# A change to a kernel

A Trainium2 kernel in Tile for eight cores. Each change is traced through the code before it is run; then its result is given, and at the end why.

## The inputs

From the reference program:

~~~python
D_MODEL = 1024
BATCH = 1
SEQ = 1024
DEPTH = 2
N_META = 16
N_MIXERS = 2
N_A_LAYERS = (DEPTH + 1) // 2
N_B_LAYERS = DEPTH // 2
SC_WIDTH = 3
D_RNN = 1280
RG_BLOCKS = 10
RG_BLOCK_DIM = D_RNN // RG_BLOCKS
RG_CONV_WIDTH = 4
RG_C = 8.0
D_FF = 2816
FFN_CONV_WIDTH = 3
RMS_EPS = 1e-6
kernel_name = "hybrid_shortconv_rglru_convffn"
_first_inputs = setup_float32
_narrow_inputs = setup_float32
~~~

The reference program's inputs, by name, type and shape, before any split over the cores:

~~~text
x: bfloat16 [1, 1024, 1024]
meta_tokens: bfloat16 [16, 1024]
norm_mix_g: bfloat16 [2, 1024]
norm_ffn_g: bfloat16 [2, 1024]
final_norm_g: bfloat16 [1024]
sc_w_in: bfloat16 [1, 1024, 3072]
sc_conv_w: bfloat16 [1, 3, 1024]
sc_w_out: bfloat16 [1, 1024, 1024]
rg_w_in: bfloat16 [1, 1024, 2560]
rg_conv_w: bfloat16 [1, 4, 1280]
rg_conv_b: bfloat16 [1, 1280]
rg_w_gate_a: bfloat16 [1, 10, 128, 128]
rg_b_gate_a: bfloat16 [1, 1280]
rg_w_gate_x: bfloat16 [1, 10, 128, 128]
rg_b_gate_x: bfloat16 [1, 1280]
rg_lambda: bfloat16 [1, 1280]
rg_w_out: bfloat16 [1, 1280, 1024]
ffn_w_up: bfloat16 [2, 1024, 5632]
ffn_conv_w: bfloat16 [2, 3, 5632]
ffn_w_down: bfloat16 [2, 2816, 1024]
~~~

## The kernel

This version passes the check below. Parts that the changes do not touch are left out, as marked.

~~~python
import numpy as np
import concourse.bass as bass
from concourse import mybir
from concourse.libnrt import (
    PhysicalAddress,
    get_dma_mask_from_physical,
    logical_to_physical_core_id,
)
from concourse.kernels.custom_comms.operand import DstId, remote_transfer
from concourse.masks import make_identity
BF = mybir.dt.bfloat16
F32 = mybir.dt.float32
I32 = mybir.dt.int32
ACTF = mybir.ActivationFunctionType
OP = mybir.AluOpType
GROUPS = [list(range(8))]
EPS = 1e-6
NT = 272
CH = ((0, 144), (144, 272))
def input_shard_spec():
    return {
        "sc_conv_w": (None, None, "hbm"),
# ... lines 23 to 33 left out
def kernel(tc, ins, outs):
    nc = tc.nc
    x, meta, out = ins["x"], ins["meta_tokens"], outs[0]
    V, S, P, T = nc.vector, nc.scalar, nc.gpsimd, nc.tensor
# ... lines 38 to 55 left out
    with const as cp, wpool as wp, apool as ap, tpool as tp, psum as pp:
        def ps_up(name="pu"):
            return pp.tile([128, 512], F32, tag="up", bufs=5, name=name)
        def ps_dn(name="pd"):
            return pp.tile([128, 512], F32, tag="dn", bufs=2, name=name)
        def ps_st(name="pst"):
            return pp.tile([128, 512], F32, tag="st", bufs=1, name=name)
        recent = []
        def wload(dst, src, after=None):
            inst = nc.sync.dma_start(out=dst, in_=src)
            for dep in ([after] if after is not None else []) + recent[-4:-3]:
                tc.add_manual_dep(
                    inst.ins,
                    dep.ins.name,
                    mybir.DependencyInfo(mybir.DependencyClass.Sync, mybir.DependencyReason.DATA),
                    reason="bounded dma queue",
                )
            recent.append(inst)
        rows = 256
        xt = [ap.tile([128, 1024], BF, tag="o", bufs=2, name=f"x{c}") for c in range(2)]
        mt = ap.tile([32, 1024], BF, tag="hbf", bufs=1, name="mt")
        ctab = cp.tile([128, 20], F32, name="ctab")
        mrow = cp.tile([16, 128], BF, name="mrow")
        prow = cp.tile([68, 128], BF, name="prow")
        frow = [cp.tile([66, 256], BF, name=f"frow{l}") for l in range(2)]
        gfin = cp.tile([128, 1024], BF, name="gfin")
# ... lines 82 to 98 left out
        scin = [wp.tile([128, 8, 3, 256], BF, tag=f"W0_{q}", name=f"scin{q}") for q in range(2)]
# ... lines 100 to 115 left out
        scout = wp.tile([128, 4, 1024], BF, tag="S", name="scout")
# ... lines 117 to 121 left out
        def load_up(l):
            tiles = []
            for q in range(6):
                w = 256 if q < 5 else 128
                t = wp.tile([128, 8, 2, 256], BF, tag="up", bufs=6, name=f"up{l}_{q}")
                for i in range(2):
                    for k in range(2):
# ... lines 129 to 131 left out
                        )
                tiles.append(t)
            return tiles
        def load_dn(l, after=None):
            ts = [wp.tile([128, 6, 1024], BF, tag=f"dn_{q}", name=f"dn{l}_{q}") for q in range(2)]
            for f in range(11):
                wload(ts[f // 6][:, f % 6, :], dn_d[l][:, f, :], after if f == 0 else None)
            return ts
        up0 = load_up(0)
        nc.sync.dma_start(
            out=gfin[:], in_=ins["final_norm_g"][:].unsqueeze(0).broadcast_to([128, 1024])
        )
        dn0 = load_dn(0)
        E = mybir.EngineType
        order = tc.manual_schedule(engines={E.PE, E.DVE, E.Activation, E.Pool})
        order.__enter__()
        ident = cp.tile([128, 128], BF, name="ident")
        make_identity(nc, ident[:])
        ones = cp.tile([128, 128], BF, name="ones")
        onec = cp.tile([128, 1], BF, name="onec")
        half = cp.tile([128, 128], BF, name="half")
        V.memset(ones[:], 1.0)
        V.memset(onec[:], 1.0 / 1024.0)
        V.tensor_scalar(out=half[:], in0=ident[:], scalar1=0.5, scalar2=None, op0=OP.mult)
        e0 = cp.tile([32, 16], BF, name="e0")
        recv = [[cp.tile([128, 8, CH[c][1] - CH[c][0]], BF, name=f"recv{s}_{c}") for c in range(2)] for s in range(2)]
        frecv = [cp.tile([128, 512], BF, name=f"frecv{q}") for q in range(4)]
        ag = cp.tile([128, 8, 10], F32, name="ag")
        for f in frecv:
            P.memset(f[:], 0.0)
        hT = cp.tile([128, 8, NT], BF, name="hT")
        pr = cp.tile([128, 84], F32, name="pr")
        cf = cp.tile([128, 5], F32, name="cf")
        hb = cp.tile([128, 10], F32, name="hb")
        G_MIX, G_FFN, SCW, RGW, RGB, BA, BX, LAM = 0, 16, 32, 44, 64, 69, 74, 79
        pend = []
        fw = [cp.tile([128, 6, 11], F32, name=f"fwsel{l}") for l in range(2)]
        def col(i):
            return pr[:, i : i + 1]
        def x_chunk(c, nm):
            s, e = CH[c]
            o = 16 if c == 0 else 0
            for kk in range(4):
                ps = ps_up("px")
                v = ps[:].rearrange("p (i n) -> p i n", i=2)
                for i in range(2):
                    ks = slice((2 * kk + i) * 128, (2 * kk + i) * 128 + 128)
                    T.matmul(v[:, i, o : o + 128], xt[c][:, ks], ident[:], start=i == 0, stop=c == 1 and i == 1)
                    if c == 0:
                        T.matmul(v[:, i, 0:16], mt[:, ks], e0[:], start=False, stop=i == 1)
                (S.copy if c else V.tensor_copy)(hT[:, 2 * kk : 2 * kk + 2, s:e], v[:, :, 0 : e - s])
                S.activation(nm.sq[:, 2 * kk : 2 * kk + 2, : e - s], v[:, :, 0 : e - s], ACTF.Square)
        def mix_params():
            ps = ps_st("ppm")
            T.matmul(ps[:, 0:16], mrow[:], ident[:16, :16], start=True, stop=True)
            V.tensor_copy(out=pr[:, 0:16], in_=ps[:, 0:16])
        def params():
            ps = ps_dn("ppr")
            T.matmul(ps[:, 0:68], prow[:], ident[:68, :68], start=True, stop=True)
            V.tensor_copy(out=pr[:, 16:84], in_=ps[:, 0:68])
        def ffn_params(l):
            full = cp.tile([128, 132], F32, name=f"fwfull{l}")
            fv = full[:].rearrange("p (q s) -> p q s", s=2)
            ps = ps_dn("pfw")
            for s in range(2):
                T.matmul(ps[:, 66 * s : 66 * s + 66], frow[l][:, s * 128 : s * 128 + 128], ident[:66, :66], start=s == 0, stop=s == 1)
            V.tensor_copy(out=fv, in_=ps[:, 0:132].rearrange("p (s q) -> p q s", s=2))
            sel = fw[l]
            f4 = full[:].rearrange("p (a b j) -> p a b j", b=2, j=11)
            V.tensor_tensor(out=sel[:], in0=f4[:, :, 1, :], in1=f4[:, :, 0, :], op=OP.subtract)
            V.scalar_tensor_tensor(
                out=sel[:], in0=sel[:], scalar=ctab[:, 16:17], in1=f4[:, :, 0, :], op0=OP.mult, op1=OP.add
            )
        sp = cp.tile([128, 5], F32, name="sp")
        def decay_logs():
            S.activation(sp[:], pr[:, LAM : LAM + 5], ACTF.Abs)
            S.activation(sp[:], sp[:], ACTF.Exp, scale=-1.0)
            S.activation(sp[:], sp[:], ACTF.Ln, bias=1.0)
        def decay_params():
            V.tensor_scalar(out=cf[:], in0=pr[:, LAM : LAM + 5], scalar1=-1.0, scalar2=0.0, op0=OP.mult, op1=OP.max)
            V.tensor_scalar(out=hb[:], in0=pr[:, BA : BA + 10], scalar1=0.5, scalar2=None, op0=OP.mult)
            V.tensor_tensor(out=cf[:], in0=cf[:], in1=sp[:], op=OP.add)
            V.tensor_scalar(out=cf[:], in0=cf[:], scalar1=-4.0, scalar2=None, op0=OP.mult)
        def rsqrt_newton(dst, src, n, src2=None):
            xe = tp.tile([128, 2], F32, tag="nx", bufs=2, name="nx")[:, :n]
            t = tp.tile([128, 2], F32, tag="nt", bufs=2, name="nt")[:, :n]
            if src2 is None:
                pend.append(lambda: V.tensor_scalar(out=xe, in0=src, scalar1=EPS, scalar2=None, op0=OP.add))
            else:
                pend.append(lambda: V.scalar_tensor_tensor(out=xe, in0=src, scalar=EPS * 1024.0, in1=src2, op0=OP.add, op1=OP.add))
            pend.append(lambda: V.tensor_scalar(
                out=t.bitcast(I32), in0=xe.bitcast(I32), scalar1=1, scalar2=None, op0=OP.logical_shift_right
            ))
            pend.append(lambda: V.tensor_scalar(
                out=dst.bitcast(I32), in0=t.bitcast(I32), scalar1=-1.0, scalar2=float(0x5F3759DF),
                op0=OP.mult, op1=OP.add,
            ))
            for c3 in (3.0, 12.0):
                if n == 1:
                    pend.append(lambda: V.tensor_scalar(out=t, in0=xe, scalar1=dst, scalar2=dst, op0=OP.mult, op1=OP.mult))
                else:
                    pend.append(lambda: V.tensor_tensor(out=t, in0=dst, in1=dst, op=OP.mult))
                    pend.append(lambda: V.tensor_tensor(out=t, in0=t, in1=xe, op=OP.mult))
                pend.append(lambda c3=c3: V.scalar_tensor_tensor(out=dst, in0=t, scalar=-c3, in1=dst, op0=OP.add, op1=OP.mult))
        def step():
            if pend:
                pend.pop(0)()
        def flush():
            while pend:
                step()
        halo = [None]
        spare = cp.tile([128, 1], F32, name="spare")
        class Norm:
            def __init__(self, c, hal, gcol):
                self.c, self.hal, self.gcol = c, hal, gcol
                self.m = CH[c][1] - CH[c][0]
                self.o = hal
                self.n = self.m + self.o
            def new_squares(self):
                self.sq = ap.tile([128, 8, 144], BF, tag="sq", bufs=1, name="sq")
            def squares(self):
                s, e = CH[self.c]
                n = self.m
                self.new_squares()
                for i in range(2):
                    self.sq_inst = S.activation(self.sq[:, 4 * i : 4 * i + 4, :n], hT[:, 4 * i : 4 * i + 4, s:e], ACTF.Square)
            def scaled(self):
                s, e = CH[self.c]
                self.hg = ap.tile([128, 8, 144], BF, tag="hg", bufs=1, name="hg")
                for k in range(8):
                    P.tensor_scalar(
                        out=self.hg[:, k, : self.m], in0=hT[:, k, s:e], scalar1=col(self.gcol + k), scalar2=1.0,
                        op0=OP.mult, op1=OP.mult,
                    )
            def stats(self):
                c, n, sq = self.c, self.m, self.sq
                st = self.st = ps_st()
                nr = 1 if c else 2
                for k in range(8):
                    T.matmul(st[:, 0:1], sq[:, k, n - 128 : n], onec[:], start=k == 0, stop=k == 7)
# ... lines 272 to 274 left out
                r = tp.tile([128, 2], F32, tag="rstd", bufs=2, name="rstd")
                rsqrt_newton(r[:, :nr], st[:, :nr], nr)
                dg = self.dg = tp.tile([128, 144], BF, tag="dg", bufs=2, name="dg")
                pend.append(lambda: V.tensor_scalar(out=dg[:, n - 128 : n], in0=ident[:], scalar1=r[:, 0:1], scalar2=0.0625, op0=OP.mult, op1=OP.mult))
                if c == 0:
                    pend.append(lambda: V.tensor_scalar(out=dg[:, 0:16], in0=ident[:, 0:16], scalar1=r[:, 1:2], scalar2=0.0625, op0=OP.mult, op1=OP.mult))
            def apply(self):
                c, n, o, hal = self.c, self.m, self.o, self.hal
                flush()
                hn = self.hn = ap.tile([128, 8, 148], BF, tag="hn", bufs=2, name="hn")
                T.matmul(self.st[:, 16 : 16 + n], ones[:], self.dg[:, :n], start=True, stop=True)
                rb = tp.tile([128, 144], BF, tag="rb", bufs=2, name="rb")
                S.copy(rb[:, :n], self.st[:, 16 : 16 + n])
                if c:
                    P.tensor_copy(out=hn[:, :, 0:hal], in_=halo[0][:, :, 0:hal])
                else:
                    P.memset(hn[:, :, 0:hal], 0.0)
                for i in range(2):
                    V.tensor_tensor(
                        out=hn[:, 4 * i : 4 * i + 4, o : o + n], in0=self.hg[:, 4 * i : 4 * i + 4, :n],
                        in1=rb[:, :n].unsqueeze(1).broadcast_to([128, 4, n]), op=OP.mult,
                    )
                if c == 0:
                    halo[0] = tp.tile([128, 8, 4], BF, tag="halo", bufs=2, name="halo")
                    P.tensor_copy(out=halo[0][:, :, 0:hal], in_=hn[:, :, 144 : 144 + hal])
            def all(self):
                self.squares()
                self.scaled()
                self.stats()
                self.apply()
        def center(src, n, w, bias=None):
            hal = len(w) - 1
            acc = tp.tile([128, 144], F32, tag="cacc", bufs=6, name="cacc")
            if bias is None:
                S.activation(acc[:, : n - hal], src[:, hal:n], ACTF.Copy, scale=w[hal])
            else:
                S.activation(acc[:, : n - hal], src[:, hal:n], ACTF.Identity, scale=w[hal], bias=bias)
            return acc
        def tap(dst, acc, src, n, w, sft):
            hal = len(w) - 1
            m = n - hal
            V.scalar_tensor_tensor(
                out=dst[:, :m], in0=src[:, hal - sft : n - sft], scalar=w[hal - sft], in1=acc[:, :m], op0=OP.mult, op1=OP.add
            )
            step()
        def send(cc, sem, src, dst):
            for arm in tc.SwitchCoreId([mybir.EngineType.Pool], n=128):
# ... lines 322 to 334 left out
            cc.wait_inc(sem, 16, acquire=[dst])
        def residual(c, add):
            s, e = CH[c]
            for i in range(2):
                V.tensor_tensor(
                    out=hT[:, 4 * i : 4 * i + 4, s:e], in0=hT[:, 4 * i : 4 * i + 4, s:e],
                    in1=add[:, 4 * i : 4 * i + 4, :], op=OP.add,
                )
        def out_proj(cc, sem, c, acts, wf, rcv, between=None):
            s, e = CH[c]
            n = e - s
            nf = len(acts)
            snd = ap.tile([128, 8, 144], BF, tag="snd", bufs=2, name="snd")
            sv = snd[:].rearrange("p k n -> p (k n)")[:, 0 : 8 * n].rearrange("p (k n) -> p k n", k=8)
            for half_ in range(2):
                if half_ and between is not None:
                    between()
                banks = [ps_dn(), ps_dn()]
                vs = [b[:].rearrange("p (i n) -> p i n", i=2) for b in banks]
                for fs in (range(nf - 2), range(nf - 2, nf)):
                    for q in range(2):
                        for i in range(2):
                            d = 4 * half_ + 2 * q + i
                            for f in fs:
                                T.matmul(vs[q][:, i, :n], wf(f, d), acts[f], start=f == 0 and i == 0, stop=f == nf - 1 and i == 1)
                        if fs[-1] == nf - 1:
                            dd = 4 * half_ + 2 * q
                            S.copy(sv[:, dd : dd + 2, :], vs[q][:, :, :n])
            send(cc, sem, sv, rcv[:])
            return lambda: residual(c, sv), lambda: residual(c, rcv)
        def preload(fn):
            S.activation(spare[:], onec[:], fn)
        def diag(tiles, i):
            return tiles[i // 8][:, i % 8, :]
        def sc_up(nm, acts):
            hn, n, m = nm.hn, nm.n, nm.m
            late = []
            def finish(j, cv, b_sb):
                ps = ps_up()
                for t in range(3):
                    T.matmul(ps[:, :m], diag(sc_diag, 4 * t + j), cv[:, t : t + m], start=t == 0, stop=t == 2)
                a = ap.tile([128, 144], BF, tag=f"act{j}", name=f"act{j}")
                V.tensor_tensor(out=a[:, :m], in0=ps[:, :m], in1=b_sb[:, :m], op=OP.mult)
                step()
                acts.append(a[:, :m])
            for j in range(4):
                w = scin[j // 2]
                cs = slice(j % 2 * 128, j % 2 * 128 + 128)
                def mm(i):
                    ps = ps_up()
                    for k in range(8):
                        T.matmul(ps[:, :n], w[:, k, i, cs], hn[:, k, :n], start=k == 0, stop=k == 7)
                    return ps
                pc, pv, pb = mm(1), mm(2), mm(0)
                c_sb = tp.tile([128, 148], F32, tag="ta", name="c_sb")
                S.copy(c_sb[:, :n], pc[:, :n])
                cv = tp.tile([128, 148], BF, tag="tb", name="cv")
                V.tensor_tensor(out=cv[:, :n], in0=c_sb[:, :n], in1=pv[:, :n], op=OP.mult)
                step()
                b_sb = tp.tile([128, 144], F32, tag="cacc", bufs=6, name="b_sb")
                S.copy(b_sb[:, :m], pb[:, 2:n])
                if late:
                    finish(*late.pop())
                late.append((j, cv, b_sb))
                if j == 3:
                    finish(*late.pop())
                yield
        def ffn_up(nm, l, up, acts):
            hn, n, m = nm.hn, nm.n, nm.m
            late = []
            def silu(yg):
                sg = tp.tile([128, 144], BF, tag="sg", bufs=3, name="sg")
                S.activation(sg[:, :m], yg[:, :m], ACTF.Silu)
                return sg
            def mult(j, sg, yv):
                a = ap.tile([128, 144], BF, tag=f"act{j}", name=f"act{j}")
                V.tensor_tensor(out=a[:, :m], in0=sg[:, :m], in1=yv[:, :m], op=OP.mult)
                acts.append(a[:, :m])
            for j in range(11):
                w = up[j // 2]
                cs = slice(j % 2 * 128, j % 2 * 128 + 128)
                wt = [[fw[l][:, 2 * t + i, j : j + 1] for t in range(3)] for i in range(2)]
                pg, pv = ps_up(), ps_up()
                for i, ps in ((1, pv), (0, pg)):
                    for k in range(8):
                        T.matmul(ps[:, :n], w[:, k, i, cs], hn[:, k, :n], start=k == 0, stop=k == 7)
                av = center(pv, n, wt[1])
                tv = tp.tile([128, 144], F32, tag="tv", bufs=2, name="tv")
                S.activation(tv[:, :m], pv[:, 1 : n - 1], ACTF.Copy, scale=wt[1][1])
                ag_ = center(pg, n, wt[0])
                tap(av, av, pv, n, wt[1], 2)
                tap(ag_, ag_, pg, n, wt[0], 2)
                yv = tp.tile([128, 144], BF, tag="yv", bufs=4, name="yv")
                P.tensor_tensor(out=yv[:, :m], in0=av[:, :m], in1=tv[:, :m], op=OP.add)
                if late:
                    late[-1][1] = silu(late[-1][1])
                if len(late) == 2:
                    mult(*late.pop(0))
                else:
                    step()
                tap(ag_, ag_, pg, n, wt[0], 1)
                late.append([j, ag_, yv])
                if j == 10:
                    late[-1][1] = silu(late[-1][1])
                    while late:
                        mult(*late.pop(0))
                yield
        def drive(gen, ins_):
            for i, _ in enumerate(gen):
                for fn in ins_.get(i, ()):
                    fn()
        def dnw(ts):
            return lambda f, d: ts[f // 6][:, f % 6, d * 128 : d * 128 + 128]
        with tc.collective(
            replica_groups=GROUPS, shared_outs=[r[:] for rr in recv for r in rr] + [ag[:]], sems=7,
        ) as cc:
            V.tensor_scalar(out=e0[:], in0=ident[:32, :16], scalar1=ctab[:32, 18:19], scalar2=None, op0=OP.mult)
            V.scalar_tensor_tensor(out=e0[:], in0=ident[:32, 16:32], scalar=ctab[:32, 19:20], in1=e0[:], op0=OP.mult, op1=OP.add)
            na, nb = Norm(0, 2, G_MIX), Norm(1, 2, G_MIX)
            warm = ps_dn("warm")
            for k in range(33):
                T.matmul(warm[:, 0:128], ones[:], ones[:], start=k == 0, stop=k == 32)
            na.new_squares()
            x_chunk(0, na)
            mix_params()
            na.scaled()
            na.stats()
            flush()
            nb.new_squares()
            x_chunk(1, nb)
            na.apply()
            nb.scaled()
            params()
            sc_diag = [ap.tile([128, 8, 128], BF, tag=f"rg{t}0", bufs=1, name="sc_diag") for t in "ab"]
            for i in range(12):
                V.tensor_scalar(out=diag(sc_diag, i), in0=ident[:], scalar1=col(SCW + i), scalar2=None, op0=OP.mult)
            actA, actB = [], []
            scw = lambda f, d: scout[:, f, d * 128 : d * 128 + 128]
            drive(sc_up(na, actA), {0: [nb.stats], 1: [flush], 2: [nb.apply, decay_logs, lambda: preload(ACTF.Silu)]})
            ffn_params(0)
            ffn_params(1)
            gb = sc_up(nb, actB)
            next(gb)
            ownA, addA = out_proj(cc, cc.sems[0], 0, actA, scw, recv[0][0])
            na = Norm(0, 2, G_FFN)
            ownA()
            decay_params()
            drive(gb, {0: [addA, na.squares, na.scaled], 1: [na.stats, flush]})
            ownB, addB = out_proj(cc, cc.sems[1], 1, actB, scw, recv[0][1])
            na.apply()
            rw = wp.tile([128, 8, 640], BF, tag="W0_0", name="rw")
            gw = wp.tile([128, 8, 640], BF, tag="W0_1", name="gw")
            wa = wp.tile([128, 5, 128], BF, name="wa")
            wx = wp.tile([128, 5, 128], BF, name="wx")
            rgout = wp.tile([128, 5, 1024], BF, tag="S", name="rgout")
# ... lines 490 to 498 left out
            wload(rgout[:, 2:5, :], rgout_d[:, 2:5, :])
            nb = Norm(1, 2, G_FFN)
            actA, actB = [], []
            rg_diag = [ap.tile([128, 16, 128], BF, tag="fo", bufs=1, name="rg_diag"), ap.tile([128, 8, 128], BF, tag="fs", bufs=1, name="rg_diag")]
            def build_diag(i):
                P.tensor_scalar(
                    out=rg_diag[i // 16][:, i % 16, :], in0=ident[:], scalar1=col(RGW + i), scalar2=1.0, op0=OP.mult, op1=OP.mult
                )
            def with_diags(first, ins_):
                for j in range(10):
                    ins_.setdefault(j, []).append(lambda j=j: build_diag(first + j))
                return ins_
            drive(ffn_up(na, 0, up0, actA), with_diags(0, {0: [ownB], 3: [addB, nb.squares, nb.scaled], 5: [nb.stats], 10: [nb.apply]}))
            gb = ffn_up(nb, 0, up0, actB)
            next(gb)
            ownA, addA = out_proj(cc, cc.sems[2], 0, actA, dnw(dn0), recv[1][0])
            na = Norm(0, 3, G_MIX + 8)
            drive(gb, with_diags(10, {0: [ownA], 2: [addA, na.squares, na.scaled], 4: [na.stats], 9: [na.apply]}))
            V.tensor_scalar(out=gfin[:], in0=gfin[:], scalar1=2.0, scalar2=None, op0=OP.mult)
            preload(ACTF.Exp)
            ownB, addB = out_proj(cc, cc.sems[3], 1, actB, dnw(dn0), recv[1][1])
            up1 = load_up(1)
            pub = cp.tile([128, 10], F32, name="pub")
            ssum = cp.tile([128, 2, 5], F32, name="ssum")
            lt = cp.tile([128, 5], F32, name="lt")
            at = [ap.tile([128, 5, 144], F32, tag=f"rga{c}", bufs=1, name="rga") for c in range(2)]
            bt = [ap.tile([128, 5, 144], F32, tag=f"rgb{c}", bufs=1, name="rgb") for c in range(2)]
            thr = ap.tile([128, 5, 144], F32, tag="rgt", bufs=1, name="rgt")
            xx = ap.tile([128, 5, 144], F32, tag="rgx", bufs=1, name="rgx")
            zz_ = ap.tile([128, 5, 144], F32, tag="rgz", bufs=1, name="rgz")
            zz = [zz_, xx]
            sqr = [ap.tile([128, 5, 144], F32, tag="rgs", bufs=1, name="rgs"), thr]
            offload = (0, 2, 4)
            gates = [ap.tile([128, 5, 144], BF, tag=f"gate{c}", bufs=1, name="gate") for c in range(2)]
            pre = ap.tile([128, 5, 16], F32, tag="pre", bufs=1, name="pre")
            def rg_in(nm, j):
                n = nm.n
                ps = ps_up()
                for k in range(8):
                    T.matmul(ps[:, :n], rw[:, k, j * 128 : j * 128 + 128], nm.hn[:, k, :n], start=k == 0, stop=k == 7)
                r = tp.tile([128, 148], BF, tag="tv", bufs=2, name="r")
                V.tensor_copy(out=r[:, :n], in_=ps[:, :n])
                step()
                return r
            def rg_conv(nm, j, r, on_dve):
                m = nm.m
                ps = ps_up()
                for t in range(4):
                    i = 5 * t + j
                    T.matmul(ps[:, :m], rg_diag[i // 16][:, i % 16, :], r[:, t : t + m], start=t == 0, stop=t == 3)
                u = tp.tile([128, 144], BF, tag="rgu", bufs=4, name="rgu")
                if on_dve:
                    V.tensor_scalar(out=u[:, :m], in0=ps[:, :m], scalar1=col(RGB + j), scalar2=None, op0=OP.add)
                else:
                    S.activation(u[:, :m], ps[:, :m], ACTF.Identity, bias=col(RGB + j))
                return u
            def rg_gates(nm, j, u):
                c, m = nm.c, nm.m
                ps = ps_dn()
                T.matmul(ps[:, 0:m], wa[:, j, :], u[:, :m], start=True, stop=False)
                T.matmul(ps[:, 256 : 256 + m], wx[:, j, :], u[:, :m], start=False, stop=True)
                acc = {"accum_out": ssum[:, 1, j : j + 1]} if c else {}
                S.activation(thr[:, j, :m], ps[:, :m], ACTF.Tanh, scale=0.5, bias=hb[:, j : j + 1], **acc)
                thi = tp.tile([128, 144], F32, tag="ta", name="thi")
                S.activation(thi[:, :m], ps[:, 256 : 256 + m], ACTF.Tanh, scale=0.5, bias=hb[:, 5 + j : 6 + j])
                P.tensor_scalar(
                    out=xx[:, j, :m], in0=thr[:, j, :m], scalar1=1.0, scalar2=cf[:, j : j + 1], op0=OP.add, op1=OP.mult
                )
                V.scalar_tensor_tensor(
                    out=bt[c][:, j, :m], in0=thi[:, :m], scalar=1.0, in1=u[:, :m], op0=OP.add, op1=OP.mult
                )
                step()
            def rg_gelu(nm, j):
                m, o = nm.m, nm.o
                ps = ps_up()
                for k in range(8):
                    T.matmul(ps[:, :m], gw[:, k, j * 128 : j * 128 + 128], nm.hn[:, k, o : o + m], start=k == 0, stop=k == 7)
                S.activation(gates[nm.c][:, j, :m], ps[:, :m], ACTF.Gelu_apprx_tanh)
            def rg_decay(nm):
                c, m = nm.c, nm.m
                S.activation(at[c][:, :, :m], xx[:, :, :m], ACTF.Exp)
                S.activation(zz[c][:, :, :m], xx[:, :, :m], ACTF.Tanh, scale=-1.0)
            def rg_decay2(nm):
                c, m = nm.c, nm.m
                V.tensor_tensor(out=sqr[c][:, :, :m], in0=at[c][:, :, :m], in1=at[c][:, :, :m], op=OP.mult)
                V.scalar_tensor_tensor(
                    out=zz[c][:, :, :m], in0=sqr[c][:, :, :m], scalar=1.0, in1=zz[c][:, :, :m], op0=OP.add, op1=OP.mult
                )
            def rg_sum_a():
                V.tensor_reduce(out=ssum[:, 0, :], in_=thr[:, :, 14:144], axis=mybir.AxisListType.X, op=OP.add)
            def rg_mult(nm):
                c, m = nm.c, nm.m
                S.activation(zz[c][:, :, :m], zz[c][:, :, :m], ACTF.Sqrt, scale=0.25)
                if c:
                    for j in range(5):
                        P.tensor_tensor(out=bt[c][:, j, :m], in0=bt[c][:, j, :m], in1=zz[c][:, j, :m], op=OP.mult)
                else:
                    V.tensor_tensor(out=bt[c][:, :, :m], in0=bt[c][:, :, :m], in1=zz[c][:, :, :m], op=OP.mult)
            hs1 = [tp.tile([128, 144], F32, tag=f"hsf{j}", bufs=2, name="hs1") for j in range(5)]
            init0 = cp.tile([128, 5], F32, name="init0")
            def rg_scan_pre():
                for j in range(5):
                    V.tensor_tensor_scan(out=pre[:, j, 0:14], data0=at[0][:, j, 0:14], data1=bt[0][:, j, 0:14], initial=0.0, op0=OP.mult, op1=OP.add)
                V.tensor_scalar(out=init0[:], in0=pre[:, :, 13], scalar1=ctab[:, 18:19], scalar2=None, op0=OP.mult)
            def rg_scan_a():
                for j in range(5):
                    V.tensor_tensor_scan(out=hs1[j][:, 14:144], data0=at[0][:, j, 14:144], data1=bt[0][:, j, 14:144], initial=init0[:, j : j + 1], op0=OP.mult, op1=OP.add)
            def rg_stages(nm, on_dve):
                r, u = {}, {}
                for i in range(7):
                    if i < 5:
                        r[i] = rg_in(nm, i)
                    if 1 <= i < 6:
                        u[i - 1] = rg_conv(nm, i - 1, r[i - 1], i - 1 < on_dve)
                    if i >= 2:
                        rg_gates(nm, i - 2, u[i - 2])
                    yield
            nb = Norm(1, 3, G_MIX + 8)
            ca = cp.tile([128, 5, 9], F32, name="ca")
            cb = cp.tile([128, 5, 9], F32, name="cb")
            cs_ = cp.tile([128, 5, 9], F32, name="cs")
            P.memset(ca[:], 0.0)
            P.memset(cb[:], 0.0)
            drive(rg_stages(na, 0), {0: [ownB], 2: [addB, nb.squares, nb.scaled], 3: [nb.stats, flush], 5: [nb.apply]})
            rg_decay(na)
            dn1 = load_dn(1, nb.sq_inst)
            gb = rg_stages(nb, 1)
            next(gb)
            next(gb)
            rg_sum_a()
            drive(gb, {1: [lambda: rg_decay2(na)]})
            gat4 = [wp.tile([128, 2, 4, 512], BF, tag="W0_0", name="gat0")]
            P.memset(gat4[0][:], 0.0)
            V.scalar_tensor_tensor(out=lt[:], in0=ssum[:, 0, :], scalar=256.0, in1=ssum[:, 1, :], op0=OP.add, op1=OP.add)
            V.tensor_tensor(out=lt[:], in0=lt[:], in1=thr[:, :, 126], op=OP.subtract)
            V.tensor_tensor(out=lt[:], in0=lt[:], in1=thr[:, :, 127], op=OP.subtract)
            V.tensor_tensor(out=lt[:], in0=lt[:], in1=cf[:], op=OP.mult)
            rg_decay(nb)
            S.activation(pub[:, 0:5], lt[:], ACTF.Exp)
            rg_decay2(nb)
            rg_mult(na)
            rg_mult(nb)
            rg_scan_pre()
            rg_scan_a()
            hs2 = ap.tile([128, 5, 128], F32, tag="rgt", bufs=1, name="hs2")
            for j in range(5):
                V.tensor_tensor_scan(out=hs2[:, j, 0:126], data0=at[1][:, j, 0:126], data1=bt[1][:, j, 0:126], initial=hs1[j][:, 143:144], op0=OP.mult, op1=OP.add)
            V.tensor_copy(out=pub[:, 5:10], in_=hs2[:, :, 125])
            inc = cc.remote_dma_broadcast_einops(ag[:], pub[:], remote_sem=cc.sems[6], repeat="R p f -> S p R f")
            cc.wait_inc(cc.sems[6], inc, acquire=[ag[:]])
            for j in range(5):
                rg_gelu(na, j)
            for j in range(5):
                rg_gelu(nb, j)
            preload(ACTF.Silu)
            gat4.append(wp.tile([128, 2, 4, 512], BF, tag="W0_1", name="gat1"))
            gat = [gat4[c][:, h] for c in range(2) for h in range(2)]
            agv = ag[:].rearrange("p r (w j) -> p w j r", w=2)
            msk = ctab[:, 0:8].unsqueeze(1).broadcast_to([128, 5, 8])
            nmsk = ctab[:, 8:16].unsqueeze(1).broadcast_to([128, 5, 8])
            V.tensor_tensor(out=ca[:, :, 1:9], in0=agv[:, 0], in1=nmsk, op=OP.max)
            V.tensor_tensor(out=cb[:, :, 1:9], in0=agv[:, 1], in1=msk, op=OP.mult)
            V.tensor_tensor_scan(
                out=cs_[:].rearrange("p j r -> p (j r)"), data0=ca[:].rearrange("p j r -> p (j r)"),
                data1=cb[:].rearrange("p j r -> p (j r)"), initial=0.0, op0=OP.mult, op1=OP.add,
            )
            V.tensor_tensor(out=init0[:], in0=cs_[:, :, 8], in1=init0[:], op=OP.add)
            last = [init0[:, j : j + 1] for j in range(5)]
            ys = []
            for c in range(2):
                acts = []
                m = CH[c][1] - CH[c][0]
                p0 = 14 if c == 0 else 0
                for j in range(5):
                    hs = tp.tile([128, 144], F32, tag=f"hsf{j}", bufs=2, name="hsf")
                    V.tensor_tensor_scan(out=hs[:, p0:m], data0=at[c][:, j, p0:m], data1=bt[c][:, j, p0:m], initial=last[j], op0=OP.mult, op1=OP.add)
                    last[j] = hs[:, 143:144]
                    a = ap.tile([128, 144], BF, tag=f"act{j}", name=f"act{j}")
                    if c == 0:
                        P.tensor_tensor(out=a[:, :p0], in0=pre[:, j, :p0], in1=gates[c][:, j, :p0], op=OP.mult)
                    eng = P if j in (0, 2) else V
                    eng.tensor_tensor(out=a[:, p0:m], in0=hs[:, p0:m], in1=gates[c][:, j, p0:m], op=OP.mult)
                    acts.append(a[:, :m])
                ys.append(acts)
            rgw = lambda f, d: rgout[:, f, d * 128 : d * 128 + 128]
            ownA, addA = out_proj(cc, cc.sems[4], 0, ys[0], rgw, recv[0][0])
            ownA()
            na, nb = Norm(0, 2, G_FFN + 8), Norm(1, 2, G_FFN + 8)
            def first_norm():
                addA()
                na.squares()
                na.scaled()
            ownB, addB = out_proj(cc, cc.sems[5], 1, ys[1], rgw, recv[0][1], first_norm)
            na.stats()
            flush()
            na.apply()
        actA, actB = [], []
        ins_ = {0: [ownB, addB, nb.squares, nb.scaled], 2: [nb.stats], 7: [nb.apply]}
        for q in range(4):
            ins_.setdefault(3 + q, []).append(lambda q=q: P.memset(gat4[1][:].rearrange("p h g d -> p (h g) d")[:, 2 * q : 2 * q + 2, :], 0.0))
        drive(ffn_up(na, 1, up1, actA), ins_)
        with tc.collective(
            replica_groups=GROUPS, shared_outs=[g[:] for g in gat4] + [f[:] for f in frecv], sems=8, stream="gather"
        ) as cg:
            def half_of(h):
                return slice(512 * h, 512 * h + 512)
            class Final:
                def __init__(self, c, acts):
                    self.c = c
                    t0 = 16 + 128 * c
                    a0 = 16 if c == 0 else 0
                    pf = self.pf = [ps_dn("pf0"), ps_dn("pf1")]
                    fs = ap.tile([128, 1024], BF, tag="fs", bufs=1, name="fs")
                    self.o = ap.tile([128, 1024], BF, tag="o", bufs=2, name="o")
                    self.fo = ap.tile([128, 1024], F32, tag="fo", bufs=1, name="fo")
                    self.ss = tp.tile([128, 2], F32, tag="ss", name="ss")
# ... lines 715 to 742 left out
                def total(self, h):
                    hs = half_of(h)
                    V.tensor_tensor(out=self.fo[:, hs], in0=self.pf[h][:], in1=frecv[2 * self.c + h][:], op=OP.add)
                    S.activation(self.o[:, hs], self.fo[:, hs], ACTF.Square, accum_out=self.ss[:, h : h + 1])
                    if h == 0:
                        P.tensor_tensor(out=self.fo[:, hs], in0=self.fo[:, hs], in1=gfin[:, hs], op=OP.mult)
                def scale(self):
                    rf = tp.tile([128, 1], F32, tag="rf", name="rf")
                    rsqrt_newton(rf[:], self.ss[:, 0:1], 1, self.ss[:, 1:2])
                    h0, h1 = half_of(0), half_of(1)
                    def first():
                        S.activation(self.o[:, h0], self.fo[:, h0], ACTF.Copy, scale=rf[:, 0:1])
                        self.gather(0)
                    def second():
                        V.scalar_tensor_tensor(out=self.o[:, h1], in0=self.fo[:, h1], scalar=rf[:, 0:1], in1=gfin[:, h1], op0=OP.mult, op1=OP.mult)
                        self.gather(1)
                    pend.append(first)
                    pend.append(second)
                def gather(self, h):
                    c = self.c
                    hs = half_of(h)
                    for arm in tc.SwitchCoreId([mybir.EngineType.Pool], n=512):
# ... lines 765 to 767 left out
                        def phys_of(q):
                            return logical_to_physical_core_id(lg % 128 - r + q, par_node, trn_type="TRN2")
                        dst = phys_of(0)
                        p0 = 64 * (r % 2)
                        sem = cg.sems[4 + 2 * c + h]
                        cg.remote_dma_fused(
                            [
                                remote_transfer(
                                    dst_ids=[DstId(rid=arm.pa.rid, pnc=PhysicalAddress.from_phys(dst).pnc)],
                                    dma_engine_mask=get_dma_mask_from_physical(ph, dst),
                                    remote_sem=sem.sem,
                                    src=self.o[p0 : p0 + 64, hs],
                                    dst=gat[2 * c + h][p0 : p0 + 64, r // 2, :],
                                )
                            ]
                        )
                        if r == 0:
                            tot = sum(bin(get_dma_mask_from_physical(phys_of(q), dst)).count("1") for q in range(8))
                            cg.wait_inc(sem, tot, acquire=[gat[2 * c + h][:]])
            gb = ffn_up(nb, 1, up1, actB)
            next(gb)
            fa = Final(0, actA)
            drive(gb, {0: [lambda: fa.total(0)], 1: [lambda: fa.total(1)], 2: [fa.scale]})
            flush()
            fb = Final(1, actB)
            fb.total(1)
            fb.scale()
            flush()
        order.__exit__(None, None, None)
        out_v = out[0].rearrange("(g c p) (h d) -> c h p g d", g=4, c=2, h=2)
# ... lines 798 to 801 left out
~~~

## The check

Each version is built for the chip and then run in the instruction-level simulator with its race detector on. The run must end, and the outputs must be finite and agree with the reference within bounds. A version can fail by a data race, a semaphore race, a deadlock, NaN or inf, wrong values, a read of memory that it has not written, or a refusal by the build. The simulator fills memory that was never written with NaN and refuses most reads of bytes that still belong to an earlier tile. Tile gives a tile its slot at its first write; tiles of one tag take their slots in the order in which the code first writes them, while other ready work may be reordered; a deadlock over slots is found when the kernel is built.

## Change 1, to the kernel above

~~~diff
--- before.py
+++ after.py
@@ -304,7 +304,7 @@
                 self.apply()
         def center(src, n, w, bias=None):
             hal = len(w) - 1
-            acc = tp.tile([128, 144], F32, tag="cacc", bufs=6, name="cacc")
+            acc = tp.tile([128, 144], F32, tag="cacc", bufs=5, name="cacc")
             if bias is None:
                 S.activation(acc[:, : n - hal], src[:, hal:n], ACTF.Copy, scale=w[hal])
             else:
@@ -391,7 +391,7 @@
                 cv = tp.tile([128, 148], BF, tag="tb", name="cv")
                 V.tensor_tensor(out=cv[:, :n], in0=c_sb[:, :n], in1=pv[:, :n], op=OP.mult)
                 step()
-                b_sb = tp.tile([128, 144], F32, tag="cacc", bufs=6, name="b_sb")
+                b_sb = tp.tile([128, 144], F32, tag="cacc", bufs=5, name="b_sb")
                 S.copy(b_sb[:, :m], pb[:, 2:n])
                 if late:
                     finish(*late.pop())
@@ -462,15 +462,17 @@
             flush()
             nb.new_squares()
             x_chunk(1, nb)
+            params()
             na.apply()
+            decay_logs()
+            preload(ACTF.Silu)
             nb.scaled()
-            params()
             sc_diag = [ap.tile([128, 8, 128], BF, tag=f"rg{t}0", bufs=1, name="sc_diag") for t in "ab"]
             for i in range(12):
                 V.tensor_scalar(out=diag(sc_diag, i), in0=ident[:], scalar1=col(SCW + i), scalar2=None, op0=OP.mult)
             actA, actB = [], []
             scw = lambda f, d: scout[:, f, d * 128 : d * 128 + 128]
-            drive(sc_up(na, actA), {0: [nb.stats], 1: [flush], 2: [nb.apply, decay_logs, lambda: preload(ACTF.Silu)]})
+            drive(sc_up(na, actA), {0: [nb.stats], 1: [flush], 2: [nb.apply]})
             ffn_params(0)
             ffn_params(1)
             gb = sc_up(nb, actB)
@@ -508,7 +510,7 @@
                 for j in range(10):
                     ins_.setdefault(j, []).append(lambda j=j: build_diag(first + j))
                 return ins_
-            drive(ffn_up(na, 0, up0, actA), with_diags(0, {0: [ownB], 3: [addB, nb.squares, nb.scaled], 5: [nb.stats], 10: [nb.apply]}))
+            drive(ffn_up(na, 0, up0, actA), with_diags(0, {0: [ownB], 3: [addB, nb.squares, nb.scaled], 5: [nb.stats], 9: [nb.apply]}))
             gb = ffn_up(nb, 0, up0, actB)
             next(gb)
             ownA, addA = out_proj(cc, cc.sems[2], 0, actA, dnw(dn0), recv[1][0])
@@ -530,7 +532,6 @@
             sqr = [ap.tile([128, 5, 144], F32, tag="rgs", bufs=1, name="rgs"), thr]
             offload = (0, 2, 4)
             gates = [ap.tile([128, 5, 144], BF, tag=f"gate{c}", bufs=1, name="gate") for c in range(2)]
-            pre = ap.tile([128, 5, 16], F32, tag="pre", bufs=1, name="pre")
             def rg_in(nm, j):
                 n = nm.n
                 ps = ps_up()
@@ -546,7 +547,7 @@
                 for t in range(4):
                     i = 5 * t + j
                     T.matmul(ps[:, :m], rg_diag[i // 16][:, i % 16, :], r[:, t : t + m], start=t == 0, stop=t == 3)
-                u = tp.tile([128, 144], BF, tag="rgu", bufs=4, name="rgu")
+                u = tp.tile([128, 144], BF, tag="rgu", bufs=6, name="rgu")
                 if on_dve:
                     V.tensor_scalar(out=u[:, :m], in0=ps[:, :m], scalar1=col(RGB + j), scalar2=None, op0=OP.add)
                 else:
@@ -559,15 +560,14 @@
                 T.matmul(ps[:, 256 : 256 + m], wx[:, j, :], u[:, :m], start=False, stop=True)
                 acc = {"accum_out": ssum[:, 1, j : j + 1]} if c else {}
                 S.activation(thr[:, j, :m], ps[:, :m], ACTF.Tanh, scale=0.5, bias=hb[:, j : j + 1], **acc)
-                thi = tp.tile([128, 144], F32, tag="ta", name="thi")
-                S.activation(thi[:, :m], ps[:, 256 : 256 + m], ACTF.Tanh, scale=0.5, bias=hb[:, 5 + j : 6 + j])
+                S.activation(bt[c][:, j, :m], ps[:, 256 : 256 + m], ACTF.Tanh, scale=0.5, bias=hb[:, 5 + j : 6 + j])
                 P.tensor_scalar(
                     out=xx[:, j, :m], in0=thr[:, j, :m], scalar1=1.0, scalar2=cf[:, j : j + 1], op0=OP.add, op1=OP.mult
                 )
+            def rg_gated(nm, j, u):
                 V.scalar_tensor_tensor(
-                    out=bt[c][:, j, :m], in0=thi[:, :m], scalar=1.0, in1=u[:, :m], op0=OP.add, op1=OP.mult
+                    out=bt[nm.c][:, j, : nm.m], in0=bt[nm.c][:, j, : nm.m], scalar=1.0, in1=u[:, : nm.m], op0=OP.add, op1=OP.mult
                 )
-                step()
             def rg_gelu(nm, j):
                 m, o = nm.m, nm.o
                 ps = ps_up()
@@ -589,44 +589,37 @@
             def rg_mult(nm):
                 c, m = nm.c, nm.m
                 S.activation(zz[c][:, :, :m], zz[c][:, :, :m], ACTF.Sqrt, scale=0.25)
-                if c:
-                    for j in range(5):
-                        P.tensor_tensor(out=bt[c][:, j, :m], in0=bt[c][:, j, :m], in1=zz[c][:, j, :m], op=OP.mult)
-                else:
-                    V.tensor_tensor(out=bt[c][:, :, :m], in0=bt[c][:, :, :m], in1=zz[c][:, :, :m], op=OP.mult)
-            hs1 = [tp.tile([128, 144], F32, tag=f"hsf{j}", bufs=2, name="hs1") for j in range(5)]
-            init0 = cp.tile([128, 5], F32, name="init0")
-            def rg_scan_pre():
                 for j in range(5):
-                    V.tensor_tensor_scan(out=pre[:, j, 0:14], data0=at[0][:, j, 0:14], data1=bt[0][:, j, 0:14], initial=0.0, op0=OP.mult, op1=OP.add)
-                V.tensor_scalar(out=init0[:], in0=pre[:, :, 13], scalar1=ctab[:, 18:19], scalar2=None, op0=OP.mult)
+                    P.tensor_tensor(out=bt[c][:, j, :m], in0=bt[c][:, j, :m], in1=zz[c][:, j, :m], op=OP.mult)
+            hs1_ = []
+            def rg_lead():
+                V.tensor_scalar(out=bt[0][:, :, 0:14], in0=bt[0][:, :, 0:14], scalar1=ctab[:, 18:19], scalar2=None, op0=OP.mult)
             def rg_scan_a():
                 for j in range(5):
-                    V.tensor_tensor_scan(out=hs1[j][:, 14:144], data0=at[0][:, j, 14:144], data1=bt[0][:, j, 14:144], initial=init0[:, j : j + 1], op0=OP.mult, op1=OP.add)
+                    V.tensor_tensor_scan(out=hs1_[0][:, j, :], data0=at[0][:, j, :], data1=bt[0][:, j, :], initial=0.0, op0=OP.mult, op1=OP.add)
             def rg_stages(nm, on_dve):
                 r, u = {}, {}
-                for i in range(7):
+                for i in range(8):
                     if i < 5:
                         r[i] = rg_in(nm, i)
                     if 1 <= i < 6:
                         u[i - 1] = rg_conv(nm, i - 1, r[i - 1], i - 1 < on_dve)
-                    if i >= 2:
-                        rg_gates(nm, i - 2, u[i - 2])
+                    if i >= 3:
+                        rg_gates(nm, i - 3, u[i - 3])
                     yield
-            nb = Norm(1, 3, G_MIX + 8)
+                for j in range(5):
+                    rg_gated(nm, j, u[j])
+            init0 = cp.tile([128, 5], F32, name="init0")
             ca = cp.tile([128, 5, 9], F32, name="ca")
             cb = cp.tile([128, 5, 9], F32, name="cb")
             cs_ = cp.tile([128, 5, 9], F32, name="cs")
             P.memset(ca[:], 0.0)
             P.memset(cb[:], 0.0)
-            drive(rg_stages(na, 0), {0: [ownB], 2: [addB, nb.squares, nb.scaled], 3: [nb.stats, flush], 5: [nb.apply]})
+            drive(rg_stages(na, 0), {0: [ownB], 2: [addB, nb.squares, nb.scaled], 4: [nb.stats, flush], 6: [nb.apply]})
+            rg_lead()
             rg_decay(na)
             dn1 = load_dn(1, nb.sq_inst)
-            gb = rg_stages(nb, 1)
-            next(gb)
-            next(gb)
-            rg_sum_a()
-            drive(gb, {1: [lambda: rg_decay2(na)]})
+            drive(rg_stages(nb, 3), {2: [rg_sum_a], 4: [lambda: rg_decay2(na)]})
             gat4 = [wp.tile([128, 2, 4, 512], BF, tag="W0_0", name="gat0")]
             P.memset(gat4[0][:], 0.0)
             V.scalar_tensor_tensor(out=lt[:], in0=ssum[:, 0, :], scalar=256.0, in1=ssum[:, 1, :], op0=OP.add, op1=OP.add)
@@ -637,12 +630,14 @@
             S.activation(pub[:, 0:5], lt[:], ACTF.Exp)
             rg_decay2(nb)
             rg_mult(na)
-            rg_mult(nb)
-            rg_scan_pre()
+            S.activation(xx[:, :, :128], xx[:, :, :128], ACTF.Sqrt, scale=0.25)
+            hs1_.append(ap.tile([128, 5, 144], F32, tag="rgs", bufs=1, name="hs1"))
+            hs1 = hs1_[0]
             rg_scan_a()
+            V.tensor_tensor(out=bt[1][:, :, :128], in0=bt[1][:, :, :128], in1=xx[:, :, :128], op=OP.mult)
             hs2 = ap.tile([128, 5, 128], F32, tag="rgt", bufs=1, name="hs2")
             for j in range(5):
-                V.tensor_tensor_scan(out=hs2[:, j, 0:126], data0=at[1][:, j, 0:126], data1=bt[1][:, j, 0:126], initial=hs1[j][:, 143:144], op0=OP.mult, op1=OP.add)
+                V.tensor_tensor_scan(out=hs2[:, j, 0:126], data0=at[1][:, j, 0:126], data1=bt[1][:, j, 0:126], initial=hs1[:, j, 143:144], op0=OP.mult, op1=OP.add)
             V.tensor_copy(out=pub[:, 5:10], in_=hs2[:, :, 125])
             inc = cc.remote_dma_broadcast_einops(ag[:], pub[:], remote_sem=cc.sems[6], repeat="R p f -> S p R f")
             cc.wait_inc(cc.sems[6], inc, acquire=[ag[:]])
@@ -662,7 +657,7 @@
                 out=cs_[:].rearrange("p j r -> p (j r)"), data0=ca[:].rearrange("p j r -> p (j r)"),
                 data1=cb[:].rearrange("p j r -> p (j r)"), initial=0.0, op0=OP.mult, op1=OP.add,
             )
-            V.tensor_tensor(out=init0[:], in0=cs_[:, :, 8], in1=init0[:], op=OP.add)
+            V.tensor_tensor(out=init0[:], in0=cs_[:, :, 8], in1=hs1[:, :, 13], op=OP.add)
             last = [init0[:, j : j + 1] for j in range(5)]
             ys = []
             for c in range(2):
@@ -675,7 +670,7 @@
                     last[j] = hs[:, 143:144]
                     a = ap.tile([128, 144], BF, tag=f"act{j}", name=f"act{j}")
                     if c == 0:
-                        P.tensor_tensor(out=a[:, :p0], in0=pre[:, j, :p0], in1=gates[c][:, j, :p0], op=OP.mult)
+                        P.tensor_tensor(out=a[:, :p0], in0=hs1[:, j, :p0], in1=gates[c][:, j, :p0], op=OP.mult)
                     eng = P if j in (0, 2) else V
                     eng.tensor_tensor(out=a[:, p0:m], in0=hs[:, p0:m], in1=gates[c][:, j, p0:m], op=OP.mult)
                     acts.append(a[:, :m])
~~~

### Trace

1. Hunks, in the diff's order.
 - `cacc` drops from 6 to 5 buffers, in `center` and for `b_sb`.
 - `params()` moves ahead of `na.apply()`. `decay_logs()` and the Silu preload follow it and leave `drive`.
 - Layer-0 FFN: `nb.apply` moves from trip 10 to trip 9.
 - The `pre` tile goes. `rgu` gets 6 buffers.
 - `rg_gates` writes its second Tanh straight into `bt[c]`. `rg_gated` is new.
 - `rg_mult` does five Pool multiplies. `rg_scan_pre` and the `hs1` list go. `rg_lead` and `hs1_` are new.
 - `rg_stages` has eight trips plus a tail. The line `nb = Norm(1, 3, G_MIX + 8)` is removed, and `init0` is declared there.
 - The nb drive is one call with `rg_sum_a` at 2 and `rg_decay2(na)` at 4.
 - `hs1` becomes one tile of tag `rgs`. `bt[1]` is multiplied on VectorE. The later `init0` and `pre` reads go to `hs1`.

2. Are five `cacc` buffers enough in program order? FFN trip j writes av(j) and ag(j), while `late` holds ag(j-1) until `late[-1][1] = silu(late[-1][1])` in trip j. With av(j-1) not yet drained by the Pool add, that is four. Older ag tiles have already been replaced by `sg`. In `sc_up` at most two `b_sb` are live. ScalarE's next `center` at j+1 needs av(j-2) or ag(j-2), whose last readers come earlier in program order. No cycle follows from 5.

3. Does the moved `params` feed `decay_logs` and `sc_diag`? `V.tensor_copy(out=pr[:, 16:84], ...)` is now issued before both, and LAM = 79 to 83 lies inside it. `prow` comes by DMA in left-out lines, as before. `decay_params` reads `sp` later. The `ps_dn` bank is free after the `warm` matmuls, which have no reader. This order holds.

4. `nb.apply` at trip 9 of `ffn_up(na)`: its `hn` is one of two buffers, the other being na's. The earlier nb `hn` was last read in `sc_up`. `flush()` inside `apply` empties `pend`. `halo[0]` was written by the na `apply`. Nothing conflicts.

5. `rgu`: five u tiles stay live until `for j in range(5): rg_gated(nm, j, u[j])`. Chunk 0 takes slots 0 to 4. Chunk 1's u0 takes slot 5, and u1 needs a slot freed by chunk 0's `rg_gated`, issued earlier. Six suffice. `drive` exhausts the generator, so the tail runs. In the tail `bt` is read and written in place, with `u` as second input, both on 128 partitions from partition 0.

6. Is `thr` overwritten by chunk 1 before `rg_sum_a` reads chunk 0? Gates now start at `if i >= 3`. `rg_sum_a` runs after trip 2 and before trip 3. `rg_decay(na)` has read `xx` before chunk 1's Pool writes. Both orders hold.

7. `rg_lead` scales `bt[0][:, :, 0:14]` by ctab column 18 before the Sqrt factor. The scan from 0 over 144 columns then gives column 13 the value that was `pre[:, 13]` times that factor, and it carries on as before. Where the factor is 0 the first 14 columns change, but the next FFN convolution reaches back only two columns, to 14. `hs1` takes tag `rgs` after sqr[0]'s last reader in `rg_decay2(na)`, and `hs1_.append` precedes `rg_scan_a`. `init0` is written by `in1=hs1[:, :, 13]` before `last` uses it. The `bt[1]` multiply on VectorE follows the Sqrt of `xx`, and m = 272 - 144 = 128 covers it.

8. What object is `nb` in `drive(rg_stages(na, 0), {0: [ownB], 2: [addB, nb.squares, nb.scaled], ...})`? The removed line `nb = Norm(1, 3, G_MIX + 8)` was its only binding there, and no added line restores it. The text between the layer-0 FFN and this drive binds only `na = Norm(0, 3, G_MIX + 8)`. So `nb` is still `Norm(1, 2, G_FFN)`: c = 1, hal = 2, m = 128, n = 130, gcol = 16. Python raises nothing, because the name exists.

9. Follow it. `nb.scaled` multiplies by `col(16 + k)`, the layer-0 FFN gain, where `G_MIX + 8` = 8 was meant. `nb.apply` makes a new `hn` tile, copies `halo[0][:, :, 0:2]` and writes tokens at columns 2 to 129. The halo was written with hal = 3 from `hn[:, :, 144 : 147]`, tokens 141 to 143, so columns 0 and 1 hold tokens 141 and 142. These are already wrong values.

10. Then `rg_stages(nb, 3)`, trip 0: `rg_in` has n = 130 and runs `V.tensor_copy(out=r[:, :n], in_=ps[:, :n])`, which writes columns 0 to 129 of the 148-column tile `r`. Trip 1: `rg_conv` runs `for t in range(4)` reading `r[:, t : t + m]`. At t = 0 that is 0 to 127, at t = 2 it is 2 to 129, and at t = 3 it is 3 to 130. Column 130 of this tile has no writer. With hal = 3 n was 131 and column 130 was the last one written.

11. What lies at column 130? Tag `tv` has two buffers, and chunk 0's r tiles wrote columns 0 to 146 of them. Thus the bytes still belong to an earlier tile, and the simulator refuses such a read. The same holds for every j, so this is met on every schedule, at the first convolution of chunk 1.

12. Could anything stop it earlier? Operand shapes agree: `hn[:, :, 0:2]` with `halo[0][:, :, 0:2]`, and slices to 131 lie inside 148 columns, so no bounds check applies. Space: `rgu` adds 2 x 288 = 576 bytes per partition, `cacc` gives back 576 and `pre` 320, so there is no growth. The gate matmuls write 128 columns at 0 and 256 of one bank, as the PSUM page of the Trainium skill allows under one `first_mm`. `nb.sq_inst` exists, since `squares` was called on the old object.

13. Weighing: the wrong gain and shifted halo would give wrong finite values, but they would show only at the output comparison. The read of `r` column 130 at t = 3 comes first and is certain. The forecast is that the run stops at that read, on bytes of another tile.

Verdict before the run: it reads memory that it has not written, or goes out of bounds (chance of passing: 3 in 100).

### Result

The version read memory that it had not written, or went out of bounds.

~~~text
concourse.bass_interp.WorkerFailure: Worker process crashed during simulation: 1 (exit code 1), 2 (exit code 1), 4 (exit code 1), 8 (exit code 1)
Worker 1 raised RuntimeError: Attempt to read data for sbuf tensor r_2723 (id: 313) accessed memory that's potentially conflicting with
- r_2601 (line 540, id: 300)
(The other workers' errors are in this exception's `raised`, and on stderr.)
~~~

## Trying a fix

Steps 8, 10 and 11 found this: the deleted `nb = Norm(1, 3, G_MIX + 8)` leaves hal at 2. The refused tile r_2723 is chunk 1's `r`; r_2601, with line 540, is the earlier `tv` tile whose bytes remain at column 130. The binding must return before the first drive.

~~~diff
--- before.py
+++ after.py
@@ -611,4 +611,5 @@
                     rg_gated(nm, j, u[j])
             init0 = cp.tile([128, 5], F32, name="init0")
+            nb = Norm(1, 3, G_MIX + 8)
             ca = cp.tile([128, 5, 9], F32, name="ca")
             cb = cp.tile([128, 5, 9], F32, name="cb")
~~~

With hal = 3, n is 131, so the copy into `r` reaches column 130 and the last conv tap reads only written columns. Gain and halo become right too. The line adds no tile, and the trips of stats and apply stay ordered. What the crash hid remains: the in-place `bt` gates, six `rgu` slots, the masked lead and `hs1` on tag `rgs`. Recounted, each order and value holds, so a pass is likely. Chance of passing: 89 in 100.

The patched version passed the check.

The pass confirms that restoring the binding closes the refused read. It was one simulator run of the whole version, so the in-place gates, the `rgu` count, the masked lead and `hs1` are not proven one by one; the patched version was not run on a chip. The patch cures the fault: chunk 1's mixer gets its own width, halo and gain again. It adds no order and gives up nothing of the change.

## Why change 1 failed

The deciding rule comes from the check: most reads of bytes that still belong to an earlier tile are refused, and the last tap's read of `r` is one of them. A tile that takes a reused slot owns only what it has written since.

Before the change, `nb = Norm(1, 3, G_MIX + 8)` protected these lines, since its n of 131 covers the largest tap slice of `rg_conv`.

By the code a chip would be harmed too (not run): in chunk 1 layer 1's mixer would use the layer-0 FFN gain, each tap that reads columns 2 to 129 would take the token after the right one, and the last tap of the last output column would take stale bytes.

The trace in hindsight. Steps 8, 10 and 11 decided it, and they hold. The message confirms the read of an earlier `r` tile's bytes; the column follows from the code.

Step 2 is false in "needs av(j-2) or ag(j-2)". With five slots and two allocations a trip, trip j+1 finds its slots at the latest once ag(j-2), av(j-1) and the tiles before them are free; ag(j-2) and av(j-1) both have their last reader in trip j-1, so its conclusion stands. Step 12 is false in "write 128 columns at 0 and 256": chunk 0 writes 144. Step 9 is false in "These are already wrong values", said of columns 0 and 1: with hal = 3 they hold tokens 141 and 142 too, and the shift begins at column 2, where token 143 is missing.

The pass of the patched version shows that `cacc`, `rgu`, `rg_lead` and `hs1` together raise no failure in the simulator.

To carry over. When a block of definitions is deleted or moved, check that each name it bound is bound anew before its next use, since a stale object of the same name raises no error; then run its widths through the consumer's largest slice.
